# A change to a kernel

A Trainium2 kernel in raw Bass. Each change is traced through the code before it is run; then its result is given, and at the end why.

## The inputs

From the reference program:

~~~python
D_MODEL = 1024
BATCH = 1
SEQ = 512
DEPTH = 2
HEAD_DIM = 64
D_FF = 4 * D_MODEL
RMS_EPS = 1e-6
RWKV_HEADS = 8
RWKV_WIDTH = RWKV_HEADS * HEAD_DIM
RWKV_DECAY_LORA = 64
RWKV_A_LORA = 64
RWKV_GATE_LORA = 128
RWKV_GN_EPS = 6.4e-4
RWKV_SIZES = (RWKV_WIDTH, RWKV_WIDTH, RWKV_WIDTH, RWKV_DECAY_LORA, RWKV_A_LORA, RWKV_GATE_LORA)
RWKV_COLS = sum(RWKV_SIZES)
GDN_HEADS = 8
GDN_WIDTH = GDN_HEADS * HEAD_DIM
GDN_CONV = 4
GDN_CHUNK = 64
GDN_SIZES = (3 * GDN_WIDTH, GDN_HEADS, GDN_HEADS, GDN_WIDTH)
GDN_COLS = sum(GDN_SIZES)
EVEN_COLS = RWKV_COLS + GDN_COLS
EVEN_MIX_WIDTH = RWKV_WIDTH + GDN_WIDTH
DSA_HEADS = 8
DSA_KV_HEADS = 2
DSA_GROUP = DSA_HEADS // DSA_KV_HEADS
DSA_WIDTH = DSA_HEADS * HEAD_DIM
IDX_HEADS = 8
IDX_DIM = 64
DSA_TOPK_MAX = 256
DSA_Q_BLOCK = 128
MOBA_HEADS = 8
MOBA_WIDTH = MOBA_HEADS * HEAD_DIM
MOBA_BLOCK = 256
MOBA_TOPK = 3
MOBA_Q_BLOCK = 32
ODD_COLS = sum(ODD_SIZES)
ODD_MIX_WIDTH = DSA_WIDTH + MOBA_WIDTH
~~~

The reference program's inputs, by name, type and shape:

~~~text
x: float32 [1, 512, 1024]
norm1_g: float32 [2, 1024]
norm2_g: float32 [2, 1024]
mlp_w1: float32 [2, 1024, 4096]
mlp_w2: float32 [2, 4096, 1024]
ev_w_in: float32 [1, 1024, 3856]
ev_w_out: float32 [1, 1024, 1024]
rwkv_mu: float32 [1, 1792]
rwkv_w0: float32 [1, 512]
rwkv_w2: float32 [1, 64, 512]
rwkv_a0: float32 [1, 512]
rwkv_a2: float32 [1, 64, 512]
rwkv_g2: float32 [1, 128, 512]
rwkv_k_k: float32 [1, 512]
rwkv_k_a: float32 [1, 512]
rwkv_r_k: float32 [1, 8, 64]
rwkv_lnx_w: float32 [1, 512]
rwkv_lnx_b: float32 [1, 512]
gdn_conv_w: float32 [1, 4, 1536]
gdn_a_log: float32 [1, 8]
gdn_dt_bias: float32 [1, 8]
gdn_norm_w: float32 [1, 64]
od_w_in: float32 [1, 1024, 2888]
od_w_out: float32 [1, 1024, 1024]
dsa_q_norm: float32 [1, 64]
dsa_k_norm: float32 [1, 64]
idx_k_ln_w: float32 [1, 64]
idx_k_ln_b: float32 [1, 64]
moba_q_norm: float32 [1, 64]
moba_k_norm: float32 [1, 64]
~~~

## The kernel

This version passes the check below. Parts that the changes do not touch are left out, as marked.

~~~python
from contextlib import ExitStack, contextmanager
import numpy as np
import concourse.bass as bass
from concourse import mybir
F32 = mybir.dt.float32
F32R = mybir.dt.float32r
I32 = mybir.dt.int32
ALU = mybir.AluOpType
ACT = mybir.ActivationFunctionType
AX = mybir.AxisListType
P = 128
SEQ = 512
D = 1024
DFF = 4096
HD = 64
# ... lines 16 to 64 left out
def trunk_kernel(nc, a, out):
    ctx = ExitStack()
    with ctx:
        def sem(name):
            return ctx.enter_context(nc.semaphore(name))
# ... lines 70 to 80 left out
        def parts(name, a_, n, w):
            return ctx.enter_context(nc.sbuf_tensor(name, [P, a_, n, w], F32R))
        AH, AL, HL, HH = (parts(n_, 1, KT, W)[:, 0] for n_ in ("a_hi", "a_lo", "h_lo", "h_hi"))
        WHB, WLB = (ctx.enter_context(nc.sbuf_tensor(n_, [P, 2, KT * USLOT], F32R)) for n_ in ("w_hi", "w_lo"))
        ps = ctx.enter_context(nc.psum_tensor("ps", [P, 8, 512], F32))
        bank = [ps[:, i, :] for i in range(8)]
# ... lines 87 to 165 left out
        HALVES = (slice(0, HD), slice(HD, P))
# ... lines 167 to 185 left out
        VR, VG, KGT, KTOK, BTOK, QIR, QIG = ([by_head(home("even")), by_head(home("odd"))] for _ in range(7))
        EUP, EDN = (home("last", 2 * PAIRS * CW).rearrange("p (j q t) -> p j q t", j=PAIRS, q=2) for _ in range(2))
        X1R, UN, VN, OR, OSQ, OSQG = (by_head(home("odd")) for _ in range(6))
# ... lines 189 to 275 left out
        (f_grow, f_kt, f_vr, f_vg, f_btok, f_ktok, f_kk, f_bd, f_kd, f_mkv, f_ks, f_u, f_y,
         f_qs, f_sr, f_sg, f_or, f_og, f_tr, f_tg) = (sem(n) for n in (
             "f_grow f_kt f_vr f_vg f_btok f_ktok f_kk f_bd f_kd f_mkv f_ks f_u f_y "
             "f_qs f_sr f_sg f_or f_og f_tr f_tg").split())
        (e_diff, e_dn, e_up, e_ra, e_kb, e_gtri, e_dsub, e_dt, r_kt, r_vr, r_vg, r_btok, r_ktok,
         r_kk, r_lt, r_rbm, r_kd, r_mkv, r_x1, r_ks, r_u, r_y, r_rs, e_state, e_og, e_oc,
         e_sqg, e_sqr, e_var, e_ln, e_rstd, e_on, r_tr, r_tg) = (sem(n) for n in (
             "e_diff e_dn e_up e_ra e_kb e_gtri e_dsub e_dt r_kt r_vr r_vg r_btok r_ktok "
             "r_kk r_lt r_rbm r_kd r_mkv r_x1 r_ks r_u r_y r_rs e_state e_og e_oc "
# ... lines 285 to 417 left out
        def _(pe):
# ... lines 419 to 519 left out
            for c in range(4):
                for i, part in enumerate(HALVES):
# ... lines 522 to 533 left out
            for part in HALVES:
                for i, rows in enumerate(HALVES):
# ... lines 536 to 564 left out
            def head_products(s, b, lhs, span, done):
                two = span.rearrange("p (a n) -> p a n", a=2)
                for j in range(PAIRS):
                    for k, first in ((0, 0), (1, 0), (0, 1), (1, 1)):
                        p = k ^ first
                        part = HALVES[p]
                        at = j * W + s * P + k * HD
                        mm = pe.matmul(ps[HALVES[k], b + p, j * P:(j + 1) * P].rearrange("p (a t) -> p a t", a=2),
                                       lhs[part, j, toks(s, k)], two[part, :, at:at + HD], start=True, stop=True)
                mm.then_inc(done, 1)
            def both_halves(b, mats, vals, start):
                for h_ in range(NH):
                    j, q = h_ // 2, h_ % 2
                    for part in HALVES:
                        mm = pe.matmul(ps[part, b, h_ * HD:(h_ + 1) * HD], mats[part, j, q, :], vals[part, j, q, :],
                                       start=(start and h_ == 0), stop=True, skip_group_check=True)
                return mm
            def one_half(k, b, mats, vals):
                part = HALVES[k]
                for h_ in range(NH):
                    j, q = h_ // 2, h_ % 2
                    mm = pe.matmul(ps[part, b, h_ * HD:(h_ + 1) * HD], mats[part, j, q, :], vals[part, j, q, :],
                                   start=True, stop=True)
                return mm
            def by_state(s, k, col, lhs, state, b=4):
                for j in range(PAIRS):
                    for p in range(2):
                        mm = pe.matmul(ps[HALVES[k], b + p, col + j * HD:col + (j + 1) * HD],
                                       lhs[HALVES[p], j, toks(s, k)], state[HALVES[p], j, :], start=True, stop=True)
                return mm
            def here(x, s):
                return x[:, :, s * P:(s + 1) * P]
            def turned_inputs(s):
                pe.wait_ge(e_gtri, s + 1)
                if s > 0:
                    pe.wait_ge(r_mkv, s)
                pe.matmul(bank[2], HEADS2, GTRI.rearrange("p j q t -> p (j q t)"), start=True, stop=True)\
                  .then_inc(f_grow, 1)
                turn(3, here(GK, s), f_kt)
                if s > 0:
                    pe.wait_ge(inv_done, 2 * s)
                turn(0, here(V, s), f_vr)
                turn(1, here(GV, s), f_vg)
            def scaled_inputs(s):
                pe.wait_ge(e_dsub, s + 1)
                pe.wait_ge(e_kb, s + 1)
                turn(2, here(B, s), f_btok)
                pe.wait_ge(r_kt, s + 1)
                turn(3, here(K, s), f_ktok)
                pe.wait_ge(r_vr, s + 1)
                pe.wait_ge(r_vg, s + 1)
                head_products(s, 0, GK, QC_KC, f_kk)
            def lower_products(s):
                pe.wait_ge(e_ra, s + 1)
                pe.wait_ge(r_btok, s + 1)
                pe.wait_ge(r_ktok, s + 1)
                head_products(s, 2, B, AD_RD, f_bd)
            def key_products(s):
                pe.wait_ge(r_kk, s + 1)
                head_products(s, 0, K, AD_RD, f_kd)
            def key_values(s):
                pe.wait_ge(r_lt, s + 1)
                pe.wait_ge(r_rbm, s + 1)
                pe.wait_ge(r_kd, s + 1)
                pe.wait_ge(r_rk, s + 1)
                both_halves(2, MK, VR[s % 2], True).then_inc(f_mkv, 1)
            def below_blocks(s, lev):
                n = 2 * LAST * s + 2 * lev
                for g, (lt, ti) in enumerate(((LTR, TIR), (LTG, TIG))):
                    pe.wait_ge(inv_t, n + (2 if lev == 0 else g + 1))
                    both_halves(g, lt, ti, True).then_inc(inv_x, 1)
            def joined_blocks(s, lev):
                n = 2 * LAST * s + 2 * lev
                for g, (qi, xm) in enumerate(((QIR, XMR), (QIG, XMG))):
                    pe.wait_ge(inv_xm, n + g + 1)
                    if lev == 0:
                        pe.wait_ge(inv_q0, 2 * s + 2)
                    else:
                        pe.wait_ge(inv_q, 2 * (LAST - 1) * s + 2 * (lev - 1) + g + 1)
                    if lev < LAST - 1:
                        both_halves(g, qi[s % 2], xm, True).then_inc(inv_y, 1)
                    else:
                        both_halves(g, xm, qi[s % 2], True).then_inc(inv_y, 1)
            def state_reads(s, k):
                c = 2 * s + k
                pe.wait_ge(e_state, c + 1)
                if s == TT - 1:
                    by_state(s, k, 0, KK, SR)
                    by_state(s, k, 4 * HD, GK, SG).then_inc(f_ks, 1)
                    return
                for col, state, near, far in ((0, SR, KK, R), (4 * HD, SG, GK, GQ)):
                    for j in range(PAIRS):
                        for lhs, out_k in ((near, k), (far, 1 - k)):
                            for p in range(2):
                                mm = pe.matmul(ps[HALVES[out_k], 4 + p, col + j * HD:col + (j + 1) * HD],
                                               lhs[HALVES[p], j, toks(s, k)], state[HALVES[p], j, :],
                                               start=True, stop=True)
                                if col and j == PAIRS - 1 and p == 1:
                                    mm.then_inc(f_ks if out_k == k else f_qs, 1)
            def solved(s, k):
                c = 2 * s + k
                if k == 0 and s > 0:
                    pe.wait_ge(r_tr, s)
                    pe.wait_ge(r_tg, s)
# ... lines 669 to 674 stand in the diff
                    cols = slice(h_ * HD, (h_ + 1) * HD)
                    for b, half, mats, vals, done in ((6, k, QIR[s % 2], X1R, f_u), (7, 1 - k, QIG[s % 2], VG[s % 2], f_y)):
                        mm = pe.matmul(ps[HALVES[half], b, cols], mats[rows, j, q, :], vals[rows, j, q, :],
                                       start=True, stop=True)
                        if h_ == NH - 1:
                            mm.then_inc(done, 1)
            def state_sums(s, k, reads_above=True):
                c, part = 2 * s + k, HALVES[k]
                if reads_above:
                    pe.wait_ge(r_rs, c + 1)
                def outer(b, lhs, rhs, start):
                    for j in range(PAIRS):
                        for p in range(2):
                            mm = pe.matmul(ps[HALVES[p], b, j * HD:(j + 1) * HD], lhs[part, j, p, :],
                                           rhs[part, j, p, :], start=(start and j == 0), stop=True,
                                           skip_group_check=True)
                    return mm
                outer(4, KTOK[s % 2], VR[s % 2], True)
                pe.wait_ge(r_u, c + 1)
                outer(4, BTOK[s % 2], UN, False).then_inc(f_sr, 1)
                pe.wait_ge(r_y, c + 1)
                outer(5, KGT[s % 2], VN, True).then_inc(f_sg, 1)
            def half_added(k, b, mats, vals):
                part = HALVES[k]
                for h_ in range(NH):
                    j, q = h_ // 2, h_ % 2
                    mm = pe.matmul(ps[part, b, h_ * HD:(h_ + 1) * HD], mats[part, j, q, :], vals[part, j, q, :],
                                   start=False, stop=True, skip_group_check=True)
                return mm
            def last_reads(s, k):
                by_state(s, k, 0, R, SR, SPARE[k])
                by_state(s, k, 4 * HD, GQ, SG, SPARE[k]).then_inc(f_qs, 1)
# ... lines 707 to 715 stand in the diff
                pe.wait_ge(masked, 3 * (s + 1))
                both_halves(6, RK[s], VR[s % 2], True)
                both_halves(6, RBM[s], UN, False).then_inc(f_or, 1)
                both_halves(7, GRK[s], VN, True).then_inc(f_og, 1)
            def turned_out(s):
                pe.wait_ge(e_on, 2 * s + 1)
                turn(6, OR.rearrange("p j q v -> p j (q v)"), f_tr)
                pe.wait_ge(e_on, 2 * s + 2)
                turn(7, OG.rearrange("p j q v -> p j (q v)"), f_tg)
            for s in range(TT):
                m, behind = s - 1, s > 0
                turned_inputs(s)
                if behind:
                    state_reads(m, 0)
                if s > 1:
                    turned_out(s - 2)
                scaled_inputs(s)
                if behind:
                    solved(m, 0)
                lower_products(s)
                if behind:
                    state_sums(m, 0)
                key_products(s)
                if behind:
                    state_reads(m, 1)
                key_values(s)
                below_blocks(s, 0)
                if behind:
                    solved(m, 1)
                joined_blocks(s, 0)
                if behind:
                    state_sums(m, 1)
                    chunk_out(m)
                for lev in range(1, LAST - 1):
                    below_blocks(s, lev)
                    joined_blocks(s, lev)
                below_blocks(s, LAST - 1)
                if s == TT - 1:
                    pe.wait_ge(r_mkv, TT)
                    state_reads(s, 0)
                    last_reads(s, 0)
                    turned_out(m)
                joined_blocks(s, LAST - 1)
            s = TT - 1
            pe.wait_ge(r_rs, 2 * s + 1)
            pe.wait_ge(masked, 3 * TT)
            both_halves(LAST_OR, RK[s], VR[s % 2], True)
            pe.wait_ge(r_tr, s)
            pe.wait_ge(r_tg, s)
            pe.wait_ge(inv_done, 2 * s + 2)
            last_chunk(s, 0)
            state_sums(s, 0, False)
            half_added(0, LAST_OR, RBM[s], UN)
            state_reads(s, 1)
            last_reads(s, 1)
# ... lines 771 to 778 stand in the diff
            turn(7, OG.rearrange("p j q v -> p j (q v)"), f_tg)
            pe.wait_ge(e_on, 2 * s + 2)
            turn(6, OR.rearrange("p j q v -> p j (q v)"), f_tr)
            keep_busy(bank[3], 1)
            pe.wait_ge(e_state, 2 * TT)
            pe.wait_ge(r_tr, TT)
            pe.wait_ge(r_tg, TT)
            pe.wait_ge(bank_read, Q0)
            pe.sem_inc(bank_filled, Q0)
            def split_unit(u, q, xh, xl, dyn_u=0, dyn_q=0, waits=None, ks=tuple(range(KT))):
                pe.wait_ge(lo_ready, dyn_u + (u + 1))
                for b in range(2):
                    cols = slice(b * P, (b + 1) * P)
                    products(take(q + b, dyn_q)[:, :],
                             [(k, w_high(u)[:, k, cols], w_low(u)[:, k, cols], xh[:, k, :], xl[:, k, :])
                              for k in ks], waits if b == 0 else None).then_inc(bank_filled, 1)
            def half_tile(o, half, wh, wl, xh, xl, waits=None, between=None):
                x_cols = columns_of(half)
                for k in range(KT):
                    if waits is not None:
                        pe.wait_ge(h_hi, waits + k + 1)
                    pe.matmul(o[:, x_cols], wh[:, k, :], xh[:, k, x_cols], start=(k == 0), stop=False)
                    pe.matmul(o[:, x_cols], wl[:, k, :], xh[:, k, x_cols], start=False, stop=False)
                if between is not None:
                    between()
                for k in range(KT):
                    if waits is not None:
                        pe.wait_ge(h_lo, waits + k + 1)
                    mm = pe.matmul(o[:, x_cols], wh[:, k, :], xl[:, k, x_cols], start=False, stop=(k == KT - 1))
                return mm
            def turned_tiles(half, tiles_):
                for b in tiles_:
                    k = 4 * half + b
                    pe.wait_ge(bank_read, 48 + q_m2[1] + max(k, 3) + 1)
                    if half == 1 and b == 0:
                        pe.wait_ge(fin_act, TT)
                    for i in range(TT):
                        mm = pe.transpose(bank[(q_m2[1] + i) % 8][:, b * P:(b + 1) * P],
                                          XT[:, k, i * P:(i + 1) * P], IDENT)
                        if b == 3:
                            mm.then_inc(fin_turned, 1)
            def by_halves():
                u0 = u_mlp[0] + 6
                for half in range(2):
                    for v, (wh, wl) in enumerate(((w_high(u0), w_low(u0)), (packed_in(AH), packed_in(AL)))):
                        if half == 0:
                            pe.wait_ge(lo_ready, 24 + (u0 + v + 1))
                        for b in range(2):
                            q = q_m2[0] + 4 + 2 * v + b
                            o = take(q, 48) if half == 0 else bank[q % 8]
                            if half == 1:
                                pe.wait_ge(cols_added, 2 * v + b + 1)
                            cols = slice(b * P, (b + 1) * P)
                            sums = (lambda: half_sums(0)) if half == 1 and v == 0 and b == 0 else None
                            half_tile(o, half, wh[:, :, cols], wl[:, :, cols], HH, HL, between=sums)\
                                .then_inc(half_filled if half == 0 else bank_filled, 1)
            def mlp(l):
                def quarter(i, first):
                    for v in range(first, 4):
                        split_unit(u_mlp[l] + v, q_m1[l] + 2 * v, AH, AL, i * 8, i * 16)
                    hidden = (lambda k: pe.wait_ge(h1_hi, i * 8 + (32 * l + k + 1)),
                              lambda k: pe.wait_ge(h1_ready, i * 8 + (32 * l + 4 + k + 1)))
                    for v in range(4):
                        split_unit(u_mlp[l] + 4 + v, q_m2[l] + 2 * v, HH, HL, i * 8, i * 16,
                                   hidden if v == 0 else None)
                n, u = 2 * l + 1, u_mlp[l]
                pe.wait_ge(lo_ready, u + 1)
                sums, tile0, tile1 = take(q_norm[n]), take(q_m1[l]), take(q_m1[l] + 1)
                for k in range(KT):
                    pe.wait_ge(h_hi, split_to(n) + k + 1)
                    for b, o in enumerate((tile0, tile1)):
                        cols = slice(b * P, (b + 1) * P)
                        pe.matmul(o[:, :], w_high(u)[:, k, cols], AH[:, k, :], start=(k == 0), stop=False)
                        pe.matmul(o[:, :], w_low(u)[:, k, cols], AH[:, k, :], start=False, stop=False)
                pe.wait_ge(sq_sum, sums_to(n + 1))
                pe.matmul(sums[:, :], ONES, SQ[n][:, 0, :], start=True, stop=True).then_inc(bank_filled, 1)
                for b, o in enumerate((tile0, tile1)):
                    cols = slice(b * P, (b + 1) * P)
                    for k in range(KT):
                        pe.wait_ge(h_lo, split_to(n) + k + 1)
# ... lines 859 to 1026 left out
        def _(act):
# ... lines 1028 to 1036 left out
            def norm(n, ready, between=lambda k: None):
                for k in range(KT):
                    act.wait_ge(bank_read, ready + k + 1)
                    act.activation(SQ[n][:, k, :], XT[:, k, :], ACT.Square).then_inc(squares, 1)
                    act.activation(AH[:, k, :], XT[:, k, :], ACT.Copy,
# ... lines 1042 to 1049 left out
            def weight_hi(u, dyn=0, q_done=None, dyn_q=0):
# ... lines 1051 to 1054 left out
                act.activation(w_high(u)[:, :, 0:w], RAW[:, u % 2, :, 0:w], ACT.Copy).then_inc(hi_ready, 1)
            def spare_hi():
# ... lines 1057 to 1059 left out
                act.activation(packed_in(AH), RAW[:, u % 2, :, 0:UW], ACT.Copy).then_inc(hi_ready, 1)
            def h_split(half):
                cols = columns_of(half)
                for k in range(KT):
                    act.wait_ge(h_ready, half * KT + k + 1)
                    act.activation(HH[:, k, cols], SQ[2][:, k, cols], ACT.Copy).then_inc(h_hi, 1)
# ... lines 1066 to 1085 left out
            def tile_hi(u):
# ... lines 1087 to 1090 left out
                act.activation(PWH[:, tile_slot(u), :, 0:w], PRAW[:, u % 2, :, 0:w], ACT.Copy).then_inc(pw_hi, 1)
# ... lines 1092 to 1109 left out
            for k in range(KT):
                act.wait_ge(p_filled, pq["x"] + k + 1)
                act.activation(PH[:, k, :], bank[(pq["x"] + k) % 8], ACT.Copy, scale=pc("norm1", k)).then_inc(p_hi, 1)
# ... lines 1113 to 1125 left out
            for x in range(len(tiles)):
# ... lines 1127 to 1149 left out
                if x == 7:
                    for c in range(4):
                        q = pq["g"] + c
                        act.wait_ge(p_filled, q + 1)
                        act.activation(G[:, c, :], bank[q % 8], ACT.Copy).then_inc(p_read[1], 1)
# ... lines 1155 to 1157 left out
                if x == 15:
# ... lines 1159 to 1161 left out
                    for p, part in enumerate(HALVES):
# ... lines 1163 to 1191 left out
            def flat4(x):
                return x.rearrange("p j q t -> p (j q t)")
            def row_exp(s):
                act.wait_ge(e_dsub, s + 1)
                act.activation(flat4(DT), flat4(DT), ACT.Exp).then_inc(e_dt, 1)
                if s > 1:
                    turned_out(s - 2)
            def token_rows(s):
                if s == 0:
                    row_exp(s)
                act.wait_ge(f_vr, s + 1)
                act.activation(flat4(VR[s % 2]), bank[0], ACT.Copy).then_inc(r_vr, 1)
                act.wait_ge(f_vg, s + 1)
                act.activation(flat4(VG[s % 2]), bank[1], ACT.Copy).then_inc(r_vg, 1)
                if s > 0:
                    row_exp(s)
                act.wait_ge(f_btok, s + 1)
                act.activation(flat4(BTOK[s % 2]), bank[2], ACT.Copy).then_inc(r_btok, 1)
                act.wait_ge(f_ktok, s + 1)
                act.activation(flat4(KTOK[s % 2]), bank[3], ACT.Copy).then_inc(r_ktok, 1)
            def product_of(b, w):
                return ps[:, b:b + 2, :].rearrange("p q (j w t) -> p j q w t", j=PAIRS, w=2)[:, :, :, w, :]
            def lower_rows(s):
                act.wait_ge(f_bd, s + 1)
                act.activation(LTR, product_of(2, 0), ACT.Copy, scale=-1.0).then_inc(r_lt, 1)
                act.activation(RBM[s], product_of(2, 1), ACT.Copy).then_inc(r_rbm, 1)
            def key_values(s):
                act.wait_ge(r_kd, s + 1)
                act.activation(RK[s], product_of(0, 1), ACT.Copy).then_inc(r_rk, 1)
                act.wait_ge(f_mkv, s + 1)
                act.activation(MKV[s], by_head(bank[2]), ACT.Copy).then_inc(r_mkv, 1)
            def solved(s, k):
                c, part = 2 * s + k, HALVES[k]
                act.wait_ge(f_qs, c + 1)
                act.activation(RQ[part, :, :], ps[HALVES[1 - k], 4:6, :], ACT.Copy).then_inc(r_rs, 1)
                act.wait_ge(f_u, c + 1)
                act.activation(flat4(UN)[part, :], ps[part, 6, :], ACT.Copy, scale=-1.0).then_inc(r_u, 1)
                act.wait_ge(f_y, c + 1)
                act.activation(flat4(VN)[part, :], ps[HALVES[1 - k], 7, :], ACT.Copy).then_inc(r_y, 1)
            def every_other(x, lev):
                return x.rearrange("p (n u b) -> p n u b", u=2, b=2 << lev)[:, :, 0, :]
            def below_blocks(s, lev):
                for g, xm in enumerate((XMR, XMG)):
                    act.wait_ge(inv_x, 2 * LAST * s + 2 * lev + g + 1)
                    if s == lev == 0:
                        act.activation(flat4(xm), bank[g], ACT.Copy).then_inc(inv_xm, 1)
                    else:
                        act.activation(every_other(flat4(xm), lev), every_other(bank[g], lev), ACT.Copy)\
                           .then_inc(inv_xm, 1)
            def out_squares(s):
                act.wait_ge(e_og, s + 1)
                act.activation(OSQG, by_head(bank[7]), ACT.Square).then_inc(e_sqg, 1)
                act.wait_ge(e_oc, s + 1)
                act.activation(OSQ, by_head(bank[6]), ACT.Square).then_inc(e_sqr, 1)
            def out_rms(s):
                act.wait_ge(e_var, 2 * s + 1)
                act.activation(RSTD[:, 0:NH], VAR[:, 0:NH], ACT.Ln, bias=GN_EPS, scale=1.0 / HD).then_inc(e_ln, 1)
                act.wait_ge(e_var, 2 * s + 2)
                act.activation(RSTD[:, NH:2 * NH], VAR[:, NH:2 * NH], ACT.Ln, bias=RMS_EPS, scale=1.0 / HD)\
                   .then_inc(e_ln, 1)
                act.wait_ge(e_ln, 2 * s + 2)
                act.activation(RSTD, RSTD, ACT.Exp, scale=-0.5).then_inc(e_rstd, 1)
            def turned_out(s):
                rows = slice(s * P, (s + 1) * P)
                act.wait_ge(f_tr, s + 1)
                for j in range(4):
                    last = act.activation(R[:, j, rows], bank[6][:, j * P:(j + 1) * P], ACT.Identity,
                                          bias=pc("lnx_b", j), scale=pc("lnx_w", j))
                last.then_inc(r_tr, 1)
                act.wait_ge(f_tg, s + 1)
                act.activation(GQ[:, :, rows], bank[7].rearrange("p (j t) -> p j t", j=4),
                               ACT.Copy, scale=pc2(GDNN)).then_inc(r_tg, 1)
            def last_out_of_state(k):
                c, part = 2 * TT - 2 + k, HALVES[k]
                act.wait_ge(f_qs, c + 1)
                act.activation(RQ[part, :, :], ps[part, SPARE[k]:SPARE[k] + 2, :], ACT.Copy).then_inc(r_rs, 1)
            def last_solved(k):
                c, part = 2 * TT - 2 + k, HALVES[k]
                act.wait_ge(f_u, c + 1)
                act.activation(flat4(UN)[part, :], ps[part, 6, :], ACT.Copy, scale=-1.0).then_inc(r_u, 1)
                if k == 1:
# ... lines 1273 to 1279 stand in the diff
                act.wait_ge(e_oc, TT)
                act.activation(OSQ, by_head(bank[LAST_OR]), ACT.Square).then_inc(e_sqr, 1)
                act.wait_ge(e_og, TT)
                act.activation(OSQG, by_head(bank[7]), ACT.Square).then_inc(e_sqg, 1)
            decays(0)
            for c in range(4):
                act.wait_ge(p_read[0], p_reads(pq["Z"] + c))
                act.activation(Z[:, c, :], Z[:, c, :], ACT.Silu).then_inc(conv_used, 1)
            act.activation(SPARE_EXP, ONES[:, 0:4], ACT.Exp)
            for s in range(TT):
                m, behind = s - 1, s > 0
                token_rows(s)
                if behind:
                    solved(m, 0)
                lower_rows(s)
                key_values(s)
                below_blocks(s, 0)
                if behind:
                    solved(m, 1)
                if s < TT - 1:
                    decays(s + 1)
                below_blocks(s, 1)
                below_blocks(s, 2)
                if s == TT - 1:
                    out_squares(m)
                below_blocks(s, 3)
                if s == TT - 1:
                    out_rms(m)
                elif behind:
                    out_squares(m)
                below_blocks(s, 4)
                if s == TT - 1:
                    last_out_of_state(0)
                    turned_out(m)
                elif behind:
                    out_rms(m)
            last_solved(0)
            act.activation(UNUSED, ONES[:, 0:4], ACT.Ln)
            last_solved(1)
            weight_hi(0)
            last_squares()
            out_rms(TT - 1)
            def norm_and_weights(l, n):
                def between(k):
                    if k % 2 == 1:
                        weight_hi(u_out[l] + k // 2 + 2, q_done=q_out[l] + k)
                norm(n, q_out[l], between)
            def mlp(l):
                def quarter(i, units):
                    for v in range(8):
                        if v < 4:
                            for b in (2 * v, 2 * v + 1):
                                sq = SQT[:, b % 4, :]
                                act.wait_ge(bank_read, i * 16 + (q_m1[l] + b + 1))
                                act.activation(sq, sq, ACT.Square).then_inc(h1_sq, 1)
                                act.wait_ge(h1_sq, i * 8 + (32 * l + b + 1))
                                act.activation(HH[:, b, :], sq, ACT.Copy).then_inc(h1_hi, 1)
                        if v < units:
                            weight_hi(u_mlp[l] + 2 + v, i * 64, q_m1[l] + 2 * v + 1, i * 16)
                with act.Fori(0, 3) as i:
                    quarter(i, 8)
                quarter(3, 5 if l == 0 else 6)
            for k in MIXED:
                act.wait_ge(mix_ready, 2 * TT - 1 if k >= 4 else 2 * TT)
                act.activation(HH[:, k, :], (R if k < 4 else GQ)[:, k % 4, :], ACT.Copy).then_inc(mix_hi, 1)
            weight_hi(1)
            norm_and_weights(0, 1)
            mlp(0)
            spare_hi()
            for k in range(4):
                act.wait_ge(bank_read, q_norm[2] - 8 + k + 1)
                act.activation(SQ[2][:, k, :], XT[:, k, :], ACT.Square).then_inc(squares, 1)
            weight_hi(u_ikv, q_done=q_norm[2] - 5)
            half_square(0, 4)
            half_square(0, 5)
            act.activation(UNUSED, ONES[:, 0:4], ACT.Ln)
            half_square(0, 6)
            half_square(0, 7)
            half_rms(0)
            half_square(1, 4)
# ... lines 1360 to 1366 left out
            def evacuate(q, tile):
                filled(q)
                act.activation(L1[:, tile, :], src(q)[:, :], ACT.Copy).then_inc(bank_read, 1)
            def value_rows(v):
                filled(q_v[v])
                for i in range(2):
                    vin = src(q_v[v])[:, i * VIW:i * VIW + P].rearrange("p (g d) -> p g d", g=2)
                    act.activation(VALL[:, 2 * v + i, 0:512].rearrange("p (g r d) -> p g r d", g=2, r=4),
                                   vin.unsqueeze(2).broadcast_to([P, 2, 4, HD]), ACT.Copy)
                act.activation(IW[:, 2 * v:2 * v + 2, :],
                               src(q_v[v])[:, 0:2 * VIW].rearrange("p (i c) -> p i c", i=2)[:, :, P:VIW],
                               ACT.Copy, scale=float(NH) ** -0.5).then_inc(bank_read, 1)
# ... lines 1379 to 1389 left out
            def mv(v):
                for i in range(TT):
                    q = q_mv[v * TT + i]
                    filled(q)
                    act.activation(VALL[:, i, 512 + v * UW:512 + (v + 1) * UW],
                                   src(q)[:, 0:UW], ACT.Copy).then_inc(bank_read, 1)
# ... lines 1396 to 1458 left out
            def out_turned(n):
# ... lines 1460 to 1464 left out
                act.activation(PT[b % 2][0][:, 0:i + 1, rows],
                               bank[4][:, 0:wdt].rearrange("p (s t) -> p s t", t=P),
                               ACT.Copy).then_inc(at_pt[0], 1)
            def sums_out(b):
# ... lines 1469 to 1471 left out
                act.activation(RB, bank[SUMS][:, :], ACT.Copy).then_inc(at_rb, 1)
            def mixed(b):
                act.wait_ge(at_pv, b + 1)
                act.activation(HH[:, b, :], PV[b % 2], ACT.Copy).then_inc(mix_hi, 1)
# ... lines 1476 to 1490 left out
            for i in range(TT):
                act.wait_ge(fin_turned, i + 1)
                act.activation(OUTT[:, i, 0:512], src(q_m2[1] + i)[:, :], ACT.Copy).then_inc(fin_act, 1)
            for i in (0, 2):
                act.wait_ge(fin_turned, TT + i + 1)
                act.activation(OUTT[:, i, 512:D], src(q_m2[1] + i)[:, :], ACT.Copy).then_inc(fin_act, 1)
# ... lines 1497 to 1499 left out
        def _(dve):
# ... lines 1501 to 1660 left out
            def product_of(b, w):
                return ps[:, b:b + 2, :].rearrange("p q (j w t) -> p j q w t", j=PAIRS, w=2)[:, :, :, w, :]
            def state_read(part, col):
                return ps[part, 4:6, col:col + 4 * HD].rearrange("p q (j v) -> p j q v", j=PAIRS)
# ... lines 1665 to 1690 left out
            def lower_products(s):
                dve.wait_ge(r_kk, s + 1)
                dve.wait_ge(inv_eye, 2 * s + 1)
                dve.copy_predicated(QIG[s % 2], blocks(MERGE[:, 0, :]), LTG).then_inc(inv_q0, 1)
                dve.wait_ge(r_lt, s + 1)
                dve.wait_ge(inv_eye, 2 * s + 2)
                dve.copy_predicated(QIR[s % 2], blocks(MERGE[:, 0, :]), LTR).then_inc(inv_q0, 1)
# ... lines 1698 to 1702 left out
            def flat4(x):
                return x.rearrange("p j q t -> p (j q t)")
            def first_inverse(s):
                for g, (ti, qi) in enumerate(((TIG, QIG), (TIR, QIR))):
                    dve.wait_ge(inv_q0, 2 * s + g + 1)
                    dve.transpose(flat4(ti), flat4(qi[s % 2])).then_inc(inv_t, 1)
            def joined_blocks(s, lev):
                n = 2 * LAST * s + 2 * lev
                inner = lev < LAST - 1
                for g, x in enumerate((TIR, TIG) if inner else (QIR[s % 2], QIG[s % 2])):
                    dve.wait_ge(inv_y, n + g + 1)
                    u, b = int(not inner), 2 << lev
                    new, made = (y.rearrange("p (h n u b) -> p h n u b", h=NH, u=2, b=b)[:, :, :, u, :]
                                 for y in (flat4(x), bank[g]))
# ... lines 1717 to 1719 left out
                if inner:
                    for g, (ti, qi) in enumerate(((TIR, QIR), (TIG, QIG))):
                        dve.wait_ge(inv_t, n + 2 + g + 1)
                        dve.transpose(flat4(qi[s % 2]), flat4(ti)).then_inc(inv_q, 1)
            def state_reads(s, k):
                c, part = 2 * s + k, HALVES[k]
                dve.wait_ge(f_ks, c + 1)
                dve.wait_ge(r_mkv, s + 1)
                dve.tensor_tensor(X1R[part], state_read(part, 0), MKV[s][part], add).then_inc(r_x1, 1)
                reads = state_read(part, 4 * HD)
                t.link(dve.tensor_tensor(reads, reads, per_head(EG, s, part=part), mul))
                dve.tensor_tensor(VG[s % 2][part], VG[s % 2][part], reads, sub).then_inc(r_ks, 1)
            def solved(s, k):
                c, part = 2 * s + k, HALVES[k]
                dve.wait_ge(f_qs, c + 1)
                t.link(dve.tensor_tensor(SG, SG, per_state(ESTATE, c), mul))
            def state_sums(s, k):
                c = 2 * s + k
                dve.wait_ge(f_sr, c + 1)
                t.link(dve.tensor_tensor(SR, SR, ps[:, 4, 0:4 * HD].rearrange("p (j v) -> p j v", j=PAIRS), add))
                dve.tensor_tensor(SR, SR, per_state(FSTATE, c), mul)
                dve.wait_ge(f_sg, c + 1)
                dve.tensor_tensor(SG, SG, ps[:, 5, 0:4 * HD].rearrange("p (j v) -> p j v", j=PAIRS), add)\
# ... lines 1743 to 2001 left out
            for g, rows in enumerate(HALVES):
                for half in HALVES:
# ... lines 2004 to 2063 left out
        def _(pool):
# ... lines 2065 to 2118 left out
            t.link(pool.tensor_scalar(QSCALE[HALVES[1], :], QSCALE[HALVES[1], :], slope(0, 0) / slope(0, 1), None, mul))
# ... lines 2120 to 2122 left out
            for part in HALVES:
# ... lines 2124 to 2143 left out
            def eyes(s):
                if s == 0:
                    pool.wait_ge(p_filled, PQ)
                if s > 1:
                    pool.wait_ge(f_y, 2 * s - 2)
                for qi in (QIG, QIR):
# ... lines 2150 to 2250 left out
~~~

## The check

Each version is built for the chip and then run in the instruction-level simulator with its race detector on. The run must end, and the outputs must be finite and agree with the reference within bounds. A version can fail by a data race, a semaphore race, a deadlock, NaN or inf, wrong values, a read of memory that it has not written, or a refusal by the build. The simulator fills memory that was never written with NaN and refuses most reads of bytes that still belong to an earlier tile.

## Change 1, to the kernel above

~~~diff
--- before.py
+++ after.py
@@ -669,6 +669,8 @@
                 pe.wait_ge(inv_done, 2 * s + 2)
                 pe.wait_ge(r_x1, c + 1)
                 pe.wait_ge(r_ks, c + 1)
+                solve_in_turn(s, k)
+            def solve_in_turn(s, k):
                 rows = HALVES[k]
                 for h_ in range(NH):
                     j, q = h_ // 2, h_ % 2
@@ -707,9 +709,8 @@
             def last_chunk(s, k):
                 c = 2 * s + k
                 pe.wait_ge(r_x1, c + 1)
-                one_half(k, 6, QIR[s % 2], X1R).then_inc(f_u, 1)
                 pe.wait_ge(r_ks, c + 1)
-                one_half(k, 7, QIG[s % 2], VG[s % 2]).then_inc(f_y, 1)
+                solve_in_turn(s, k)
             def chunk_out(s):
                 pe.wait_ge(r_u, 2 * s + 2)
                 pe.wait_ge(r_y, 2 * s + 2)
@@ -771,8 +772,8 @@
             last_chunk(s, 1)
             pe.wait_ge(r_u, 2 * s + 2)
             half_added(1, LAST_OR, RBM[s], UN).then_inc(f_or, 1)
+            pe.wait_ge(r_y, 2 * s + 2)
             one_half(0, 7, GRK[s], VN)
-            pe.wait_ge(r_y, 2 * s + 2)
             one_half(1, 7, GRK[s], VN).then_inc(f_og, 1)
             keep_busy(bank[3], 5)
             pe.wait_ge(e_on, 2 * s + 1)
@@ -1273,7 +1274,7 @@
                     act.wait_ge(f_qs, c + 1)
                     act.activation(RQ[part, :, 0:256], ps[part, SPARE[k]:SPARE[k] + 2, 0:256], ACT.Copy).then_inc(r_rss, 1)
                 act.wait_ge(f_y, c + 1)
-                act.activation(flat4(VN)[part, :], ps[part, 7, :], ACT.Copy).then_inc(r_y, 1)
+                act.activation(flat4(VN)[part, :], ps[HALVES[1 - k], 7, :], ACT.Copy).then_inc(r_y, 1)
                 if k == 1:
                     act.activation(RQ[part, :, 256:512], ps[part, SPARE[k]:SPARE[k] + 2, 256:512], ACT.Copy).then_inc(r_rs, 1)
             def last_squares():
~~~

### Trace

1. Hunks, in order.
 - 669: `solved` keeps its waits and calls `solve_in_turn(s, k)`, which holds the old loop: banks 6 and 7, `f_u`, `f_y`.
 - 707: `last_chunk` waits `r_x1` and `r_ks`, then calls `solve_in_turn` in place of two `one_half` calls. Bank 7's output moves from `HALVES[k]` to `HALVES[1 - k]`.
 - 771: PE's wait on `r_y` 2s+2 moves ahead of `one_half(0, 7, GRK[s], VN)`.
 - 1273: ACT's `VN` copy in `last_solved` reads `ps[HALVES[1 - k], 7, :]`.

2. Names and counts. The nested function takes `s, k`, sets `rows` itself and uses closure names only; `c` is not needed in it. It is defined before the PE program calls it. At h_=7 it increments `f_u` once (bank 6) and `f_y` once (bank 7). With s=3, `last_chunk(3, 0)` brings both to 7 and `last_chunk(3, 1)` to 8, the same totals as the removed calls. `solved` for chunks 0 to 5 is unchanged in effect.

3. Values and operands. For k=0 the bank 7 matmul contracts partitions 0–63 of `QIG` and `VG` and writes partitions 64–127. ACT copies partitions 64–127 into `VN[0:64]`. For k=1 it contracts 64–127, writes 0–63, and ACT copies into `VN[64:128]`. Writer and reader moved together. Bank 6 keeps half k, which `UN` still reads. Starts at 0 and 64 are on the 32-partition grid that the tensor engine page of the Trainium skill gives for tile positions.

4. Does either interleaved stream destroy the other's data? Each matmul has `start=True` and its own 64 columns. The PSUM page of the Trainium skill says such a start clears written-bits over the bank and quadrants but leaves data. Banks 6 and 7 hold no open sum here. The accumulating `half_added` goes to `LAST_OR`; its number is not printed, but 6 and 7 are rewritten by `last_chunk` and `one_half(0/1, 7, ...)` in the earlier code, so a live sum cannot sit there.

5. First use, k=0, bank 7 half 1. Earlier occupant: chunk 2's turned output. PE waits `r_tr` 3 and `r_tg` 3, which ACT posts after reading banks 6 and 7 in `turned_out(2)`. That transpose itself waited `e_on`, after the squares and variance work. Nothing still reads the newly used half.

6. Second use, k=1: can PE write bank 7 half 0 while ACT still reads bank 7? `last_solved(0)` reads half 1. Between them `state_sums(s, 0, False)` waits `r_u` 7 and `r_y` 7 before its outer products, so that read has ended. ACT may then read bank 6 half 1 after `f_u` 8 while PE finishes bank 7 half 0: different banks.

7. Could `SPARE[1]` banks overlap the new half? Its values are unprinted, but `by_state` writes them only in half k, so half 1 for k=1, and ACT's second `RQ` copy reads that half after the `VN` copy. The new k=1 write is in half 0 of bank 7. `SPARE[0]` was drained by the `r_rs` 7 wait before `last_chunk(s, 0)`.

8. The final writes to bank 7. Half 0 now holds chunk 7's solve result until ACT copies it. `one_half(0, 7, GRK[s], VN)` overwrites exactly that half. In the new order PE first passes `pe.wait_ge(r_y, 2 * s + 2)`, value 8, posted by that `VN` copy on completion. The same wait orders row tile 64's solve writes before row tile 0's output writes, the case of different row tiles in one bank. `one_half(1, ...)` writes half 1, whose solve result was read by `r_y` 7. With the wait left below, this would have raced; the move closes it.

9. Does the earlier joint wait, or the moved one, make a cycle? In printed DVE `state_reads`, `r_x1` then `r_ks` need `f_ks` and `r_mkv`, not `f_u`. DVE's final call order is left out. `last_solved(1)` waits `f_u`, `f_qs` and `f_y`; `last_reads(s, 1)` and `last_chunk(s, 1)` post these before PE reaches `r_y` 8. No ACT wait ahead of `r_y` needs `f_og`.

10. SBUF reuse: `VN[0:64]` is overwritten after `f_y` 7, which follows the `chunk_out(2)` reads in PE order, and the tensor engine page has matmuls complete in program order. `VN[64:128]` is rewritten after `f_y` 8, likewise later. `one_half(0)` reads partitions 0–63, written by `r_y` 7.

11. Weighing. No fault was found in the printed lines. The riskiest access is the write of bank 7 half 0 by `one_half(0, ...)` over the unread solve result; the moved `r_y` 2s+2 wait orders it. The remaining doubt is the unprinted DVE order at the last chunk. The forecast is that the version passes.

Verdict before the run: it passes the check (chance of passing: 90 in 100).

### Result

The version passed the check.

## Why change 1 passed

A near version failed with a data race:

~~~text
PsumBankConflict: PSUM bank conflict (core 0): PE WRITE(ps) and the earlier Activation READ(ps) both use PSUM bank 7, partitions 0-31, and nothing orders them: the earlier instruction is Activation instruction #265 and engine PE is only synchronized with Activation instructions through #263.
Prior Instruction I-9344 : ACT Activation wait:S[f_y]>=8 out=[dt.float32@lower_set+1821864:[[28224, 64], [1, 512]]] in=[dt.float32@ps_set+3584:[[4096, 64], [1, 512]], 0, 1, 0] func=ActivationFunctionType.Copy  update:S[r_y]++1
[cut]
~~~

From that version to this one:

~~~diff
--- before.py
+++ after.py
@@ -773,6 +773,6 @@
             pe.wait_ge(r_u, 2 * s + 2)
             half_added(1, LAST_OR, RBM[s], UN).then_inc(f_or, 1)
+            pe.wait_ge(r_y, 2 * s + 2)
             one_half(0, 7, GRK[s], VN)
-            pe.wait_ge(r_y, 2 * s + 2)
             one_half(1, 7, GRK[s], VN).then_inc(f_og, 1)
             keep_busy(bank[3], 5)
~~~

The riskiest place is the end of the last chunk in the PE program. `solve_in_turn(3, 1)` now writes its bank 7 result to `HALVES[0]`, partitions 0–63, and ACT copies it from there into `VN`. `one_half(0, 7, GRK[s], VN)` overwrites those same partitions. The line that keeps it right is `pe.wait_ge(r_y, 2 * s + 2)`, value 8 for s=3, now above that call; the copy itself posts the eighth `r_y`.

The near version had the wait one line lower. Its message names an ACT read at `ps_set+3584` (7 × 512, bank 7 from partition 0) waiting `S[f_y]>=8` and posting `S[r_y]++1`: this `VN` copy. PE was synchronized through #263 only, the read being #265. #263 is likely the `UN` copy that posts `r_u` 8, PE's last wait before the write.

In the kernel before the change the low position was safe: the k=1 copy read `HALVES[1]`, which `one_half(1, ...)` overwrites, and the half 0 read had ended at `r_y` 7.

The deciding rule, from the PSUM page and the message alike, is that a PE write and an ACT read of one bank and quadrant need ordering. On a chip the unordered pair could collide; not run.

The trace in hindsight. The forecast was right, and step 8 decided it: it named the write, the unread half and the moved wait, and said the old position would race.

Step 6 is false in "waits `r_u` 7 and `r_y` 7 before its outer products": `outer(4, KTOK[s % 2], VR[s % 2], True)` comes before the `r_u` wait, and `r_y` guards only `outer(5, ...)`. Its conclusion stands, because both waits still precede `last_chunk(s, 1)`.

Step 4 inferred that `LAST_OR` is neither 6 nor 7, and step 7 worked without the values of `SPARE`; both are unprinted. Step 9 left the final DVE order open; the pass settles that no deadlock arose in the simulator.

To carry over. When a change moves a matmul result to the other partition half of a PSUM bank, find the next writer of that half and check that its wait covers the reader's new position, since a wait placed for the old half may sit one call too late.
